# A change to a kernel

A Trainium2 kernel in Tile. Each change is traced through the code before it is run; then its result is given, and at the end why.

## The inputs

From the reference program:

~~~python
D_MODEL = 1024
BATCH = 1
SEQ = 2048
DEPTH = 1
D_MIX = D_MODEL
D_GLA = D_MIX // 2
D_MLA = D_MIX - D_GLA
GLA_HEADS = 4
GLA_DV = D_GLA // GLA_HEADS
GLA_DK = GLA_DV // 2
GLA_QK = GLA_HEADS * GLA_DK
GLA_GATE_RANK = 16
GLA_TAU = 16.0
GLA_CHUNK = 64
MLA_HEADS = 4
MLA_DV = D_MLA // MLA_HEADS
MLA_D_NOPE = 128
MLA_D_ROPE = 64
MLA_Q_RANK = 256
MLA_KV_RANK = 128
ROPE_THETA = 10000.0
Q_BLOCK = 128
RMS_EPS = 1e-6
LN_EPS = 1e-5
DEEPNORM_ALPHA = (2.0 * DEPTH) ** 0.25
DEEPNORM_BETA = (8.0 * DEPTH) ** -0.25
IN_SPLITS = (GLA_QK, GLA_QK, D_GLA, D_GLA, GLA_GATE_RANK, GLA_GATE_RANK,
             MLA_Q_RANK, MLA_KV_RANK, MLA_D_ROPE, D_MLA)
IN_COLS = sum(IN_SPLITS)
kernel_name = "hymba_gla_mla_deepnorm_encoder"
~~~

The reference program's inputs, by name, type and shape:

~~~text
x: float32 [1, 2048, 1024]
positions: int32 [1, 2048]
w_in: float32 [1, 1024, 2528]
gla_wg2_fwd: float32 [1, 16, 256]
gla_bg_fwd: float32 [1, 256]
gla_wg2_bwd: float32 [1, 16, 256]
gla_bg_bwd: float32 [1, 256]
gla_norm_g: float32 [1, 128]
mla_q_norm_g: float32 [1, 256]
mla_w_uq: float32 [1, 256, 768]
mla_kv_norm_g: float32 [1, 128]
mla_w_ukv: float32 [1, 128, 1024]
w_out: float32 [1, 1024, 1024]
ln_g: float32 [1, 1024]
ln_b: float32 [1, 1024]
~~~

## The kernel

This version passes the check below. Parts that the changes do not touch are left out, as marked.

~~~python
import math
from contextlib import ExitStack, contextmanager
import numpy as np
import concourse.bass as bass
import concourse.tile as tile
from concourse import mybir
F32 = mybir.dt.float32
F32R = mybir.dt.float32r
I32 = mybir.dt.int32
AF = mybir.ActivationFunctionType
ALU = mybir.AluOpType
AX = mybir.AxisListType
PSUM = bass.MemoryType.PSUM
DRAM = bass.MemoryType.DRAM
P = 128
S = 2048
D = 1024
NK = D // P
NCH = S // P
H = 4
# ... lines 21 to 49 left out
intra.2 kt.2 v1.3 v1.3 x.4 state.1 state.2 ipa.3 intra.2 intra.2 ipg.3 z.3 ipg.3 state.2 state.2 z.3 ipg.3
bst.2 z.3 bst.2 ipg.3 z.3 state.2 sums.3 sums.3 v3.3 sums.3 v3.3 gs.3 gs.3 sums.3 av.2 sums.3 state.2 sums.3
av.2 av.2 gs.3 cw.3 gs.3
"""
STEPS_A = {(0, 4): [("q", "prev"), ("k", "prev")], (1, 4): [("kt", "prev"), ("lrT", "cur")],
           (1, 7): [("z", "cur"), ("cw", "cur"), ("intra", "prev")], (2, 3): [("state", "prev")],
           (3, 3): [("av", "prev")]}
STEPS_A_LAST = {**STEPS_A, (1, 6): [("z", "cur"), ("cw", "cur")], (1, 7): [("intra", "prev")]}
ENGINES = tuple(getattr(mybir.EngineType, n) for n in ("PE", "Activation", "DVE", "Pool", "SP"))
LATE_ORDER = ENGINES[1], ENGINES[3], ENGINES[4]
RND = 1.5 * 2.0 ** 23
SUM_DVE = (0, 1, 2, 5)
SUM_POOL = (3, 4, 6, 7)
PLACE = dict(
    copy=0.73,
    max=1.21,
    sub=(9.47, 8.65, 7.39, 7.37, 7.49, 6.63, 6.95, 7.44),
    exp=(10.18, 9.95, 7.63, 9.15, 8.26, 9.12, 7.84, 8.01),
    hi=(10.39, 10.41, 9.81, 10.32, 9.82, 10.74, 10.53, 10.47),
    lo=(11.99, 11.22, 11.21, 12.62, 11.98, 11.51, 10.87, 10.63),
    pv=(12.35, 12.1, 11.89, 12.65, 12.27, 12.25, 12.14, 11.45),
    acc=(12.45, 11.78, 12.32, 0, 10.57, 11.24, 10.03, 9.22),
    acc0=10.78,
    tmax=1.26,
    rmax=1.27,
    bmax=1.48,
    tot=11.2,
    tsum=12.04,
    rcp=13.55,
    keep=14.21,
    oh=12.34,
    ol=12.99,
    y=16.55,
    yc=16.9,
)
PLACE_LAST = dict(
    max=(1.21,) * 7 + (0.72,),
    copy=(0.73,) * 7 + (1.0,),
    sub=(9.67, 8.74, 8.38, 6.77, 10.45, 3.53, 9.53, 5.55),
    exp=(10.14, 9.35, 10.49, 8.31, 13.01, 14.59, 17.1, 18.05),
    hi=(10.43, 11.83, 12.21, 14.39, 15.18, 22.96, 28.7, 34.03),
    lo=(15.35, 16.07, 20.38, 20.41, 24.45, 25.82, 33.5, 36.25),
    pv=(16.29, 16.53, 21.45, 24.62, 26.22, 30.32, 41.89, 43.83),
    acc=(11.54, 13.81, 13.58, 13.82, 21.36, 25.57, 30.56, 39.92),
)
PRE_W, PRE_BLOCK = 4, 9
PLACE_OUT = dict(
    hi0=(-26.0, -16.05, -6.97, 34.17),
    lo0=(-23.84, -12.96, -6.1, 40.96),
    gate=(-20.72, -12.46, -4.41, 43.92),
    hi1=(-19.28, -11.15, 1.03, 47.74),
    lo1=(-16.82, -9.22, 22.19, 48.77),
    pre_hi=1.22,
    pre_lo=3.57,
    w_hi=0.74,
    w_step=6.49,
    w_lo=4.26,
    part=(1.05, 2.03, 5.45, 8.05, 10.24, 17.37, 21.96, 27.24),
    whole=(24.99, 55.73),
    sum=(38.16, 49.19),
)
SETUP_C = ("lset", "u15", "u14", "wS", "wH", "wL", "pb0", "wa0", "wh0", "wl0", "pb1", "wa1", "wh1", "wl1")
# ... lines 112 to 119 stand in the diff
    ipb=(-0.014, 0.701),
    ipc=(0.026, 0.723),
    ipd=(0.056, 0.811),
    Ob=(0.141, 0.861),
# ... lines 124 to 133 stand in the diff
    rml=(0.352, 0.993),
    cq=(0.519, 1.042),
    ckv=(0.513, 1.1),
    vh=(0.732, 1.218),
    krsh=(0.45, 0.972),
    cqTh=(0.624, 1.184),
# ... lines 140 to 148 stand in the diff
    ssm=(0.277, 0.958),
    rmd=(0.401, 1.006),
    krf=(0.208, 0.848),
    cqTl=(0.758, 1.284),
    ckvTl=(0.687, 1.321),
    qrf=(0.853, 1.411),
    qrTl=(1.25, 1.687),
    xl=(-0.154, 0.109),
# ... lines 157 to 164 stand in the diff
    qrfa=(0.95, 1.459),
    lS=(-0.504, 0.261),
    lq=(-0.391, -0.03),
# ... lines 168 to 174 stand in the diff
    gm3=0.837,
    gm4=0.845,
    sgm=1.17,
    pq=1.435,
    qah=1.501,
    qal=1.59,
    sqa=1.629,
    sqr=1.869,
    lset=-1.3,
    u15=-0.21,
    u14=0.25,
    wS=-0.163,
    wH=0.341,
    wL=0.47,
    pb0=-0.328,
    wa0=0.287,
    wh0=0.516,
    wl0=0.654,
    pb1=-0.256,
    wa1=-0.068,
    wh1=0.165,
    wl1=0.556,
)
PLACE_C_FIRST = dict(
    ipa=(-1.874, 0.381),
    ipb=(-1.582, 0.655),
    ipc=(-0.643, 0.818),
    ipd=(-0.491, 0.847),
    Ob=(0.066, 0.896),
# ... lines 204 to 213 stand in the diff
    rml=(0.101, 0.976),
    cq=(0.33, 1.098),
    ckv=(0.414, 1.115),
    vh=(0.521, 1.151),
    krsh=(0.247, 0.988),
    cqTh=(0.547, 1.205),
# ... lines 220 to 228 stand in the diff
    ssm=(0.095, 0.913),
    rmd=(0.194, 1.009),
    krf=(-0.407, 0.869),
    cqTl=(0.579, 1.316),
    ckvTl=(0.54, 1.33),
    qrf=(0.968, 1.46),
    qrTl=(1.322, 1.703),
    xl=(1.031, 1.013),
# ... lines 237 to 244 stand in the diff
    qrfa=(1.04, 1.476),
    lS=(-1.12, -1.093),
    lq=(-1.8, 0.09),
# ... lines 248 to 254 stand in the diff
    gm3=0.82,
    gm4=0.83,
    sgm=1.056,
    pq=1.431,
    qah=1.57,
    qal=1.599,
    sqa=1.706,
    sqr=1.92,
)
PLACE_C_LAST = dict(
    ipa=(-0.123, 0.104),
    ipb=(-0.04, 0.303),
    ipc=(-0.004, 0.42),
    ipd=(0.042, 0.445),
    Ob=(0.0, 0.299),
# ... lines 270 to 279 stand in the diff
    rml=(0.162, 0.878),
    cq=(0.463, 1.041),
    ckv=(0.35, 1.075),
    vh=(0.865, 1.252),
    krsh=(0.33, 0.782),
    cqTh=(0.52, 1.143),
# ... lines 286 to 294 stand in the diff
    ssm=(0.103, 0.733),
    rmd=(0.254, 1.022),
    krf=(0.139, 0.6),
    cqTl=(0.598, 1.211),
    ckvTl=(0.88, 1.703),
    qrf=(0.795, 1.556),
    qrTl=(1.081, 2.186),
    xl=(-0.244, 0.3),
# ... lines 303 to 310 stand in the diff
    qrfa=(0.871, 2.029),
    lS=(-0.721, -0.203),
    lq=(-0.287, -0.357),
# ... lines 314 to 320 stand in the diff
    gm3=1.859,
    gm4=1.953,
    sgm=2.042,
    pq=1.525,
    qah=1.948,
    qal=2.911,
    sqa=3.492,
    sqr=3.147,
)
def _trunc(v, bits):
    m, e = math.frexp(v)
    h = math.ldexp(math.floor(m * 2 ** bits), e - bits)
    return h, v - h
class K:
    def __init__(self, tc, ins, out):
        self.tc, self.nc, self.ins, self.out = tc, tc.nc, ins, out
        self.ulate = []
        self.parts = {}
    def hi(self, dst, src, eng="act"):
        nc = self.nc
        if eng == "act":
            return nc.scalar.activation(dst, src, AF.Copy).ins
        else:
            return nc.vector.tensor_copy(dst, src).ins
    def lo(self, dst, src, hi, eng="dve"):
        e = self.nc.vector if eng == "dve" else self.nc.gpsimd
        return e.tensor_tensor(dst, src, hi.bitcast(F32), ALU.subtract).ins
    def after(self, *ins):
        s = ExitStack()
        for i in ins:
            s.enter_context(self.tc.issue_after(i))
        return s
    @contextmanager
    def in_order(self, last, engines=None):
        traced = self.nc.cur_bb.bb.instructions
        end = traced[-1]
        yield
        n = next(k for k in reversed(range(len(traced))) if traced[k] is end) + 1
        for i in traced[n:]:
            if i.engine in (engines or ENGINES):
                if i.engine in last:
                    self.tc.add_manual_dep(i, last[i.engine].name, mybir.DependencyInfo(
                        mybir.DependencyClass.NoSync, mybir.DependencyReason.DATA), reason="in_order")
                last[i.engine] = i
    @contextmanager
    def part(self, name):
        traced = self.nc.cur_bb.bb.instructions
        end = traced[-1]
        yield
        n = next(k for k in reversed(range(len(traced))) if traced[k] is end) + 1
        for i in traced[n:]:
            self.parts.setdefault((i.engine, name), []).append(i)
    def merge(self, engine, names):
        prev = None
        for n in names.split():
            i = self.parts[engine, n].pop(0)
            if prev is not None:
                self.tc.add_manual_dep(i, prev.name, mybir.DependencyInfo(
                    mybir.DependencyClass.NoSync, mybir.DependencyReason.DATA), reason="in_order")
            prev = i
        return prev
    def mm3(self, out, ah, al, bh, bl, start=True, stop=True):
        mm = self.nc.tensor.matmul
        mm(out, ah, bh, start=start, stop=False)
        mm(out, ah, bl, start=False, stop=False)
        mm(out, al, bh, start=False, stop=stop)
    def rsqrt_a(self, pool, u, n, name, ps=None):
# ... lines 388 to 394 left out
        nc.scalar.activation(y, l, AF.Exp, scale=-0.5)
        return u, y, t, w, r
    def rsqrt_b(self, u, y, t, w, r):
# ... lines 398 to 400 left out
        nc.vector.tensor_scalar(t, w, -0.5, 1.5, ALU.mult, ALU.add)
# ... lines 402 to 413 left out
    def load_ws(self, pool, srcs, ncols, tag, on_pool=(), high_first=False):
        names = lambda p: [f"{tag}{p}{k}" for k in range(NK)]
        raw = [pool.tile([P, ncols], F32, tag=tag, name=n) for n in names("r")]
        for r, src in zip(raw, srcs):
# ... lines 418 to 421 left out
        if high_first:
            for h, r in zip(wh, raw):
                self.hi(h, r)
        for k, n in enumerate(names("l")):
            wl = pool.tile([P, ncols], F32R, tag=tag, name=n)
            if not high_first:
                self.hi(wh[k], raw[k])
            self.lo(wl, raw[k], wh[k], "pool" if k in on_pool else "dve")
# ... lines 430 to 450 left out
    def run(self):
        tc, nc, ins = self.tc, self.nc, self.ins
        with ExitStack() as top:
            cp = top.enter_context(tc.tile_pool(name="const", bufs=1))
            self.cp = cp
            dp = top.enter_context(tc.tile_pool(name="scr", bufs=1, space=DRAM))
# ... lines 457 to 463 left out
            self.oa_s = [dp.tile([P, H, P], F32, name=f"oa_s{c}") for c in range(NCH)]
# ... lines 465 to 467 left out
            ident = cp.tile([P, P], F32, name="ident")
            self.ident = ident
            self.gkv_c = cp.tile([P, 1], F32, name="gkv_c")
            self.gn_c = cp.tile([P, 1], F32, name="gn_c")
# ... lines 472 to 474 left out
            self.gp, self.ip, self.tr = pspool("gp"), pspool("ip"), pspool("tr")
# ... lines 476 to 481 left out
            self.xab = wgs.enter_context(tc.tile_pool(name="xab", bufs=2, side="right"))
# ... lines 483 to 492 left out
            rp = top.enter_context(tc.tile_pool(name="res", bufs=1, side="right", reuse_waits="tile"))
            self.ckvT_h = rp.tile([P, NKT, P], F32R, name="ckvT_h")
            self.ckvT_l = rp.tile([P, NKT, P], F32R, name="ckvT_l")
            self.kr = rp.tile([P, NKT, P], F32R, name="krs")
            self.vh = rp.tile([P, NKT, P], F32R, name="vh")
            self.vl = rp.tile([P, NKT, P], F32R, name="vl")
# ... lines 499 to 501 left out
            self.wof = top.enter_context(tc.tile_pool(name="wof", bufs=PRE_W, side="right", reuse_waits="tile"))
            self.attention()
    def rope_angles(self, pos_i, pos_f, invf, hpi):
# ... lines 505 to 510 left out
        def nround(mod):
            V.tensor_scalar(n, A, 1.0 / mod, RND, ALU.mult, ALU.add)
            V.tensor_scalar(n, n, RND, None, ALU.subtract)
        def take(dst, c):
            V.scalar_tensor_tensor(dst, n, -c, dst, ALU.mult, ALU.add)
# ... lines 516 to 535 left out
        V.tensor_tensor(A, A, r2, ALU.add)
# ... lines 537 to 547 left out
    def rope_tables(self, hpi):
# ... lines 549 to 551 left out
        keep(nc.scalar.activation(self.cos, self.cos, AF.Sin, scale=-1.0, bias=hpi))
        keep(nc.scalar.preload_act_table_set(EXP_LN))
        V.tensor_scalar(self.sin[:, :, 0, :], self.sin[:, :, 1, :], -1.0, None, ALU.mult)
    def sweep_a(self):
        tc, nc, ins, cp = self.tc, self.nc, self.ins, self.cp
        with ExitStack() as ctx:
            wp = ctx.enter_context(tc.tile_pool(name="wa", bufs=1, reuse_waits="tile"))
            xp, ip, tr, gp = self.xab, self.ip, self.tr, self.gp
# ... lines 560 to 575 left out
            with tc.tile_pool(name="sta", bufs=1, reuse_waits="tile") as sta:
# ... lines 577 to 581 left out
                for g, (_, n) in enumerate(A_GROUPS):
# ... lines 583 to 599 left out
                    if g == 1:
                        nc.sync.dma_start(self.ident, ins["ident"])
                nc.sync.dma_start(wgf, ins["wg"])
                with self.in_order(worder):
                    self.hi(wgh, wgf[:, :H * P])
                    nc.vector.scalar_tensor_tensor(wg.rearrange("p h d -> p (h d)"), wgh.bitcast(F32),
                                                   wgf[:, H * P:], wgf[:, :H * P], ALU.mult, ALU.add)
# ... lines 607 to 612 left out
            cst = dict(Sb=Sb, mask=mask, rmask=rmask, wg=wg, g1=g1, tr=tr, gp=gp)
# ... lines 614 to 635 left out
            for k, raw in enumerate(self.wgr):
                nc.sync.dma_start(raw, ins["wB"][k, :, 0:512])
# ... lines 638 to 675 left out
    def products(self, d, g, after=lambda g, k: None):
# ... lines 677 to 679 left out
        if i == 0 and g == 2:
            pt = self.gp.tile([P, 1024], F32, tag="gp", name=f"ipa{c}_{g}")
# ... lines 682 to 691 left out
        if i == 0 or i > 3:
            for n in ((("lr", "qx"), ("ql", "kx", "v1"), ("kl", "v3")) if i else (("lr",), ("q2", "k2", "v1"), ("v3",)))[g]:
# ... lines 694 to 716 left out
    def turn(self, d, n, src):
        t = d["g1"].tile([P, H, 2, 32], F32, tag=f"{n}x", name=f"{n}x_{d['c']}")
        self.nc.vector.transpose(t.rearrange("p h a t -> p (h a t)"), src)
        dst = self.qk_s["qk".index(n)][d["c"]].rearrange("(a r) h (b t) -> b r h a t", a=2, b=4)
        for b in range(4):
            self.nc.sync.dma_start(dst[b], t[32 * b:32 * b + 32])
# ... lines 723 to 766 left out
    def gate_products(self, c, xh, xl, pool):
        tag = "gp" if pool is self.gp else "ip"
        pg = self.pg = pool.tile([P, 2, 512] if tag == "gp" else [P, 1, 512], F32, tag=tag, name=f"ipg{c}")[:, 0]
# ... lines 770 to 800 left out
    def ga_lrT(self, d):
        nc, c = self.nc, d["c"]
        tp = d["tr"].tile([P, 512], F32, tag="tr", name=f"lrT{c}")
        nc.tensor.transpose(tp[:98, :P], d["lr"].bitcast(F32), self.ident)
# ... lines 805 to 808 left out
    def ga_z(self, d):
        nc, c = self.nc, d["c"]
        V, Ac = nc.vector, nc.scalar
        z = d["tr"].tile([P, 512], F32, tag="tr", name=f"z{c}")
# ... lines 813 to 819 left out
        Ac.activation(za, za, AF.Exp, scale=-1.0)
# ... lines 821 to 827 left out
    def ga_sums(self, d):
# ... lines 829 to 831 left out
        f2 = lambda t: t.rearrange("p h t -> p (h t)")
        V.tensor_tensor_scan(f2(b)[0:64], f2(rmask)[0:64], f2(za)[0:64], 0.0, ALU.mult, ALU.add)
        yield
        V.tensor_tensor_scan(f2(b)[64:128, ::-1], f2(rmask)[64:128, ::-1], f2(za)[64:128, ::-1],
                             0.0, ALU.mult, ALU.add)
# ... lines 837 to 848 left out
        Ac.activation(E2, b, AF.Exp, scale=-TAU_INV)
        yield
        Ac.activation(b, b, AF.Exp, scale=TAU_INV)
        yield
    def ga_cw(self, d):
        self.nc.scalar.activation(self.cw[:, d["c"]], d["cl"], AF.Exp, scale=TAU_INV)
        yield
    def ga_q(self, d):
        nc, c = self.nc, d["c"]
        qT = d.get("qT")
        if qT is None:
            qT = d["tr"].tile([P, H, P], F32, tag="tr", name=f"qT{c}")
            for h in range(H):
                nc.tensor.transpose(qT[:, h], d["q2"][:, h].rearrange("p a d -> p (a d)"), self.ident)
# ... lines 863 to 867 left out
    def ga_k(self, d):
        nc, c = self.nc, d["c"]
        kT = d.get("kT")
        if kT is None:
            kT = d["tr"].tile([P, H, P], F32, tag="tr", name=f"kT{c}")
            for h in range(H):
                nc.tensor.transpose(kT[:, h], d["k2"][:, h].rearrange("p a d -> p (a d)"), self.ident)
# ... lines 875 to 878 left out
    def ga_kt(self, d):
        nc, c = self.nc, d["c"]
        kt = d["tr"].tile([P, H, P], F32, tag="tr", name=f"kt{c}")
        for h in range(H):
            nc.tensor.transpose(kt[:, h], d["kd"][:, h], self.ident)
# ... lines 884 to 887 left out
    def ga_intra(self, d):
        nc, c = self.nc, d["c"]
        Ap = d["gp"].tile([P, 2, H, P], F32, tag="gp", name=f"Ap{c}")
# ... lines 891 to 895 left out
        nc.scalar.activation(At, Ap[:, 1], AF.Copy)
# ... lines 897 to 899 left out
    def ga_av(self, d):
        nc, c = self.nc, d["c"]
        Op = d["gp"].tile([P, 2, H, P], F32, tag="gp", name=f"Op{c}")[:, 0]
# ... lines 903 to 906 left out
        nc.scalar.activation(oi, Op, AF.Copy)
        self.store(c).dma_start(self.oi_s[c], oi.rearrange("p h t -> p (h t)"))
        yield
    def ga_state(self, d):
        nc, c = self.nc, d["c"]
        Sb, cw = d["Sb"], self.cw[:, c]
        lo, up = slice(0, 64), slice(64, 128)
        Up = d["gp"].tile([P, 2, H, P], F32, tag="gp", name=f"Up{c}")[:, 0]
# ... lines 915 to 925 left out
        if c > 0:
            nc.gpsimd.tensor_tensor(Sb[up], Sb[up], Us[up], ALU.add)
        yield
    def ga_bst(self, d):
        nc, c, Sb, cw = self.nc, d["c"], d["Sb"], self.cw[:, d["c"]]
        up = slice(64, 128)
        f2 = lambda t: t.rearrange("p h t -> p (h t)")[up]
        col = lambda j: cw[up, j, :, None].to_broadcast([64, H, P])
        if c == NCH - 1:
            nc.sync.dma_start(self.su_s[c][up], f2(Sb))
# ... lines 936 to 939 left out
        self.store(c).dma_start(self.su_s[c][up], f2(Sm))
# ... lines 941 to 944 left out
    def late_gates(self):
# ... lines 946 to 966 left out
        self.late_gate(NCH - 2, *self.xlate[1], self.gp)
# ... lines 968 to 973 left out
    def sweep_c(self):
        with ExitStack() as ctx:
            self.w1 = ctx.enter_context(self.tc.tile_pool(name="wk2", bufs=1, reuse_waits="tile"))
            self.sm = ctx.enter_context(self.tc.tile_pool(name="smc", bufs=2, reuse_waits="tile"))
# ... lines 978 to 981 left out
            Sf = self.w1.tile([64, H, P], F32, tag="Sf", name="Sf", bufs=2)
# ... lines 983 to 997 left out
            for d in chunks:
                for n in range(4):
                    put("ip" + "abcd"[n], d["st"], self.c_ip, d, n, j=d["j"])
                for n in CHUNK_C:
                    if (d["st"] or n not in FETCH_C) and (d["c"] < NCH - 1 or n not in ("Sf1", "Sf2")):
# ... lines 1003 to 1007 left out
    def su_lset(self):
        nc, ins, w1 = self.nc, self.ins, self.w1
        self.gq = self.bc.tile([P, 2], F32, name="gq")
        self.gkv_b = w1.tile([P, H, P], F32, tag="oT", name="gkv_b")[:, 0]
        t1 = w1.tile([P, 2, 512], F32, tag="qa", name="wkr")
        self.wkT = t1[:, 0].rearrange("p (h l) -> p h l", h=H)
        self.wqr = t1[:, 1].rearrange("p (c d) -> p c d", c=2)
        self.wqT = w1.tile([P, H, 256], F32, tag="gm", name="wqT")
        for t, n in ((self.gq, "gq_col"), (self.gkv_b, "gkv_bc"), (self.wqr, "wqr"), (self.wkT, "wkT"),
                     (self.wqT, "wqT"), (self.gkv_c, "gkv_col"), (self.gn_c, "gn_col")):
# ... lines 1018 to 1023 left out
    def su_wS(self):
        nc, gq, wqr = self.nc, self.gq, self.wqr
        nc.scalar.activation(gq, gq, AF.Copy, scale=QK_SCALE)
        for ct in range(2):
            nc.scalar.activation(wqr[:, ct], wqr[:, ct], AF.Copy, scale=gq[:, ct:ct + 1])
# ... lines 1029 to 1032 left out
    def absorb_w(self, ct):
        pa = self.pa = self.tr.tile([P, H, P], F32, tag="tr", name=f"pabs{ct}")
# ... lines 1035 to 1037 left out
    def scale_w(self, ct):
        wa = self.w1.tile([P, H, P], F32, tag=f"qrT{'hl'[ct]}", name=f"wabs{ct}")
# ... lines 1040 to 1050 left out
    def c_pz(self, s, n):
        last = s["st"] == NCH // 2 - 1
        if n == 0:
            s["pz"] = self.gp.tile([P, H, 256], F32, tag="gp", name=f"pz{s['st']}")
# ... lines 1055 to 1066 left out
    def c_gm1(self, s):
        s["gm"] = self.w1.tile([P, H, 256], F32, tag="gm", name=f"gm{s['st']}")
        self.nc.scalar.activation(s["gm"], s["pz"], AF.Exp, scale=-1.0)
    def c_gm2(self, s):
        self.nc.scalar.activation(s["gm"], s["gm"], AF.Ln, bias=1.0)
    def c_gm3(self, s):
        self.nc.scalar.activation(s["gm"], s["gm"], AF.Exp, scale=-1.0)
# ... lines 1074 to 1080 left out
    def c_pq(self, s):
        pq = s["pq"] = self.gp.tile([P, H, 256], F32, tag="gp", name=f"pq{s['st']}")
        f2 = lambda t, ct: t[:, ct].rearrange("p a t -> p (a t)")
        for h in range(H):
            for ct in range(2):
                self.mm3(pq[:, h], self.wabs_h[:, ct, h], self.wabs_l[:, ct, h], f2(s["cqT_h"], ct), f2(s["cqT_l"], ct),
                         start=(ct == 0), stop=(ct == 1))
    def c_qah(self, s):
        s["qh"] = self.w1.tile([P, H, 256], F32R, tag="qa", name=f"qah{s['st']}")
        self.hi(s["qh"], s["pq"])
    def c_qal(self, s):
        s["ql"] = self.w1.tile([P, H, 256], F32R, tag="gm", name=f"qal{s['st']}")
        self.lo(s["ql"], s["pq"], s["qh"])
    def c_sqa(self, s):
        b, qs = self.of_step(s)
        for t, dst in zip((s["qh"], s["ql"]), self.qa_s[b]):
            self.nc.sync.dma_start(dst[:, :, qs], t.bitcast(F32))
    def c_sqr(self, s):
        b, qs = self.of_step(s)
        for t, dst in zip(s["qrT"], self.qr_s[b]):
            for pr in range(2):
                self.nc.sync.dma_start(dst[2 * pr:2 * pr + 2, :, qs].rearrange("h d t -> (h d) t"),
# ... lines 1103 to 1119 left out
    def c_sqm(self, d):
        sq = self.w1.tile([P, 256], F32, tag="sqm", name=f"sqm{d['c']}")
        ss = d["ssm"] = self.sm.tile([P, 2], F32, tag="ssm", name=f"ssm{d['c']}")
        Ac = self.nc.scalar
        Ac.activation(sq, d["pm"][:, 0:256], AF.Square, accum_out=ss[:, 0:1])
        Ac.activation(sq[:, 0:P], d["pm"][:, 256:384], AF.Square, accum_out=ss[:, 1:2])
    def c_ssm(self, d):
        for i, n in ((0, 256), (1, 128)):
            ss = d["ssm"][:, i:i + 1]
            self.nc.vector.tensor_scalar(ss, ss, 1.0 / n, RMS_EPS, ALU.mult, ALU.add)
# ... lines 1130 to 1133 left out
    def c_cq(self, d):
        d["cq"] = self.w1.tile([P, 256], F32, tag="cq", name=f"cq{d['c']}")
        self.nc.scalar.activation(d["cq"], d["pm"][:, 0:256], AF.Copy, scale=d["rm"][:, 0:1])
    def c_ckv(self, d):
        d["ckv"] = self.w1.tile([P, P], F32, tag="ckv", name=f"ckv{d['c']}")
        self.nc.scalar.activation(d["ckv"], d["pm"][:, 256:384], AF.Copy, scale=d["rm"][:, 1:2])
    def c_krf(self, d):
        d["kr"] = self.w1.tile([P, 1, 64], F32, tag="krf", name=f"krf{d['c']}")
        d["krt"] = self.rope(d["kr"], d["pm"][:, 384:448].rearrange("p (h d) -> p h d", h=1), d["c"], 1)
    def c_krfa(self, d):
        self.nc.gpsimd.tensor_tensor(d["kr"], d["kr"], d["krt"], ALU.add)
    def c_krsh(self, d):
        d["krs"] = self.w1.tile([P, 2, 64], F32R, tag="krs", name=f"krs{d['c']}")
# ... lines 1147 to 1152 left out
        self.lo(self.vl[:, d["c"]], d["ckv"], self.vh[:, d["c"]], "pool")
    def c_tm(self, d):
        tp = d["tm"] = self.tr.tile([P, 4, P], F32, tag="tr", name=f"tm{d['c']}")
        for i, src in enumerate((d["cq"][:, 0:P], d["cq"][:, P:2 * P], d["ckv"],
                                 d["krs"].rearrange("p a d -> p (a d)").bitcast(F32))):
            self.nc.tensor.transpose(tp[:, i], src, self.ident)
    def c_cqTh(self, d):
        s = d["step"]
        if "cqT_h" not in s:
            for p in "hl":
                s[f"cqT_{p}"] = self.w1.tile([P, 2, 2, P], F32R, tag=f"cqT_{p}", name=f"cqT_{p}{d['st']}")
        self.hi(s["cqT_h"][:, :, d["j"]], d["tm"][:, 0:2])
    def c_cqTl(self, d):
        s, j = d["step"], d["j"]
        self.lo(s["cqT_l"][:, :, j], d["tm"][:, 0:2], s["cqT_h"][:, :, j])
    def c_ckvTh(self, d):
        self.hi(self.ckvT_h[:, d["c"]], d["tm"][:, 2])
    def c_ckvTl(self, d):
        self.lo(self.ckvT_l[:, d["c"]], d["tm"][:, 2], self.ckvT_h[:, d["c"]])
    def c_krT(self, d):
        self.hi(self.kr[:, d["c"]], d["tm"][:, 3])
    def c_pqr(self, d):
        pq = d["pqr"] = self.tr.tile([P, 512], F32, tag="tr", name=f"pqr{d['c']}")
        s, j = d["step"], d["j"]
        for ct in range(2):
            self.mm3(pq[:, :256], s["cqT_h"][:, ct, j], s["cqT_l"][:, ct, j], self.wqr_h[:, ct], self.wqr_l[:, ct],
                     start=(ct == 0), stop=(ct == 1))
    def c_qrf(self, d):
        d["qr"] = self.w1.tile([P, H, 64], F32, tag="qrf", name=f"qrf{d['c']}")
        d["qrt"] = self.rope(d["qr"], d["pqr"][:, :256].rearrange("p (h d) -> p h d", h=H), d["c"], H)
    def c_qrfa(self, d):
        self.nc.gpsimd.tensor_tensor(d["qr"], d["qr"], d["qrt"], ALU.add)
    def c_tq(self, d):
        tq = d["tq"] = self.tr.tile([P, 4, P], F32, tag="tr", name=f"tq{d['c']}")
        for pr in range(2):
            self.nc.tensor.transpose(tq[:, pr], d["qr"][:, 2 * pr:2 * pr + 2].rearrange("p h d -> p (h d)"), self.ident)
    def c_qrTh(self, d):
        s = d["step"]
        if "qrT" not in s:
            s["qrT"] = [self.w1.tile([P, 2, 2, P], F32R, tag=f"qrT{p}", name=f"qrT{p}{d['st']}") for p in "hl"]
        self.hi(s["qrT"][0][:, :, d["j"]], d["tq"][:, 0:2])
    def c_qrTl(self, d):
        qrT, j = d["step"]["qrT"], d["j"]
        self.lo(qrT[1][:, :, j], d["tq"][:, 0:2], qrT[0][:, :, j])
    def gl_load(self, d, tag, src):
        d[tag] = self.wl.tile([P, H, P], F32, tag=tag, name=f"{tag}{d['c']}", bufs=3 if tag == "ub" else 2)
        self.nc.sync.dma_start(d[tag].rearrange("p h t -> p (h t)"), src[d["c"]])
    def c_lS(self, d):
        self.gl_load(d, "SU", self.su_s)
    def c_lq(self, d):
        self.gl_load(d, "qdb", self.qd_s)
    def c_lo(self, d):
        self.gl_load(d, "oib", self.oi_s)
    def c_lu(self, d):
        self.gl_load(d, "ub", self.u_s)
    def c_Sf1(self, d):
        d["Sf"], self.Sf = self.Sf, self.w1.tile([64, H, P], F32, tag="Sf", name=f"Sf{d['c']}", bufs=2)
        cw = self.cw[0:64, d["c"]]
        self.nc.gpsimd.tensor_tensor(self.Sf, d["Sf"], cw[:, 2, :, None].to_broadcast([64, H, P]), ALU.mult)
    def c_Sf2(self, d):
        self.nc.gpsimd.tensor_tensor(self.Sf, self.Sf, d["SU"][0:64], ALU.add)
    def c_M(self, d):
# ... lines 1215 to 1240 stand in the diff
        d["og"] = self.w1.tile([P, H, P], F32, tag="og", name=f"og{d['c']}", bufs=2)
        self.nc.scalar.activation(d["og"], d["Ob"], AF.Square)
    def c_ss(self, d):
        V = self.nc.vector
        ss = d["ss"] = self.sm.tile([P, H], F32, tag="ss", name=f"ss{d['c']}")
        V.tensor_reduce(d["rp"][:, :H], d["og"], AX.X, ALU.add)
        V.tensor_scalar(ss, d["rp"][:, :H], 1.0 / P, RMS_EPS, ALU.mult, ALU.add)
    def c_rgl(self, d):
        d["rg"] = self.rsqrt_a(self.sm, d["ss"], H, f"rg{d['c']}", d["rp"][:, H:])
    def c_rgd(self, d):
        d["rg"] = self.rsqrt_b(*d["rg"])
    def c_og(self, d):
# ... lines 1253 to 1267 stand in the diff
        s4 = src.rearrange("p h (a d) -> p h a d", a=2)
        cos = self.cos[:, c, None, :].to_broadcast([P, 2 * n, 32])
        V.tensor_tensor(dst.rearrange("p h (a d) -> p (h a) d", a=2),
                        src.rearrange("p h (a d) -> p (h a) d", a=2), cos, ALU.mult)
        sin = self.sin[:, c]
        for a in range(2):
            V.tensor_tensor(t[:, :, a], s4[:, :, 1 - a], sin[:, None, a].to_broadcast([P, n, 32]), ALU.mult)
        return t.rearrange("p h a d -> p h (a d)")
    def silu(self, pool, g, shape, tag, name):
        nc = self.nc
        t = self.sl = pool.tile(shape, F32, tag=tag, name=f"{tag}{name}", bufs=3 if tag == "ub" else 1)
        nc.scalar.activation(t, g, AF.Exp, scale=-1.0)
        yield 0
        nc.scalar.activation(t, t, AF.Ln, bias=1.0)
        yield 1
        nc.scalar.activation(t, t, AF.Exp, scale=-1.0)
        yield 2
        nc.vector.tensor_tensor(t, g, t, ALU.mult)
        yield 3
    def attention(self):
        tc, nc = self.tc, self.nc
        mm = nc.tensor.matmul
        V, G, Ac = nc.vector, nc.gpsimd, nc.scalar
        NP = NKT // 2
        with ExitStack() as ctx:
            qp = self.wz
            sp = ctx.enter_context(tc.tile_pool(name="sp", bufs=NP + 4, reuse_waits="tile"))
            bp = ctx.enter_context(tc.tile_pool(name="bp", bufs=2, reuse_waits="tile"))
            bs = ctx.enter_context(tc.tile_pool(name="bs", bufs=2, reuse_waits="tile"))
            bank = lambda n, bufs=1: ctx.enter_context(tc.tile_pool(name=n, bufs=bufs, space=PSUM, reuse_waits="tile"))
            pM, pO, pX, pA, pS = bank("pM"), bank("pO"), bank("pX"), bank("pA"), bank("pS", 2)
            blocks = [(h, b) for b in range(NQB) for h in range(H)]
            nb = len(blocks)
            stt = [dict(s=[None] * NP) for _ in blocks]
            def fetch(i):
                h, b = blocks[i]
                q = stt[i]["q"] = []
                for p, src in zip("hl", self.qa_s[b]):
                    q.append(qp.tile([P, QB], F32R, tag="wz", name=f"q{p}{i}"))
                    nc.sync.dma_start(q[-1].bitcast(F32), src[:, h])
                for p, src in zip("hl", self.qr_s[b]):
                    q.append(qp.tile([P, QB], F32R, tag="wz", name=f"r{p}{i}"))
                    for r in (slice(0, 64), slice(64, 128)):
                        nc.sync.dma_start(q[-1][r].bitcast(F32), src[h])
            def scores(i, j):
                d = stt[i]
                qh, ql, rh, rl = d["q"]
                ps = d["ps", j] = pS.tile([P, 2, QB], F32, tag="pS", name=f"pS{i}_{j}")
                for e in range(2):
                    kh, kl, kr = (t[:, 2 * j + e] for t in (self.ckvT_h, self.ckvT_l, self.kr))
                    mm(ps[:, e], kh, qh, start=True, stop=False)
                    mm(ps[:, e], kh, ql, start=False, stop=False)
                    mm(ps[:, e], kl, qh, start=False, stop=False)
                    mm(ps[:, e], kr, rh, start=False, stop=False)
                    mm(ps[:, e], kr, rl, start=False, stop=True)
            def copy(i, j):
                d = stt[i]
                d["s"][j] = sp.tile([P, 2, QB], F32, tag="s", name=f"s{i}_{j}")
                Ac.activation(d["s"][j], d["ps", j], AF.Copy)
            def smax(i, j):
                d = stt[i]
                s = d["s"][j]
# ... lines 1330 to 1337 left out
            def tmax(i):
                d = stt[i]
                d["x"] = pX.tile([P, 4, P], F32, tag="x", name=f"mx{i}")
                for e in range(4):
                    nc.tensor.transpose(d["x"][:, e], d["rm"][:, e * P:(e + 1) * P], self.ident)
# ... lines 1343 to 1346 left out
            def bmax(i):
                d = stt[i]
                d["mb"] = pM.tile([P, QB], F32, tag="mb", name=f"mb{i}")
                for e in range(4):
                    nc.tensor.transpose(d["mb"][:, e * P:(e + 1) * P], d["mc"][:, e:e + 1].to_broadcast([P, P]),
                                        self.ident)
# ... lines 1353 to 1367 left out
            def acc0(i):
                d = stt[i]
                d["ap"] = pA.tile([P, QB], F32, tag="ap", name=f"ap{i}")
                Ac.activation(d["ap"], d["s"][SUM_DVE[0]][:, 0], AF.Copy)
            def acc(i, j):
                d = stt[i]
                s = d["s"][j]
                if j in SUM_DVE or i == nb - 1:
                    for e in range(2):
                        if j != SUM_DVE[0] or e:
                            V.tensor_tensor(d["ap"], d["ap"], s[:, e], ALU.add)
                elif j == SUM_POOL[1]:
                    d["as"] = self.keep.tile([P, 2, QB], F32, tag="acc", name=f"acc{i}")
                    G.tensor_tensor(d["as"], d["s"][SUM_POOL[0]], s, ALU.add)
                else:
                    G.tensor_tensor(d["as"], d["as"], s, ALU.add)
# ... lines 1384 to 1392 left out
            def tot(i):
# ... lines 1394 to 1398 left out
                V.tensor_tensor(d["ap"], d["ap"], d["as"][:, 1], ALU.add)
                V.tensor_tensor(d["as"][:, 0], d["ap"], d["as"][:, 0], ALU.add)
# ... lines 1401 to 1403 left out
            def tsum(i):
                d = stt[i]
                d["x"] = close(i, [P, 4, P], f"sx{i}", (pA, "ap"))
                for e in range(4):
                    nc.tensor.transpose(d["x"][:, e], d["as"][:, 0, e * P:(e + 1) * P], self.ident)
            def rcp(i):
                d = stt[i]
                rc = bs.tile([P, 4], F32, tag="rc", name=f"rc{i}")
                V.tensor_reduce(rc, d["x"], AX.X, ALU.add)
# ... lines 1413 to 1417 left out
            def turn(i):
                d = stt[i]
                t = pA.tile([P, QB], F32, tag="ap", name=f"rt{i}")
                nc.tensor.transpose(t[0:4, 0:P], d["rc"], self.ident)
                d["rt"] = t[0:4, 0:P]
            def rows(i):
                h, b = blocks[i]
                rr = bs.tile([4, P], F32, tag="rm", name=f"rt{i}", bufs=1)
                Ac.activation(rr, stt[i]["rt"], AF.Copy)
# ... lines 1427 to 1441 left out
            def yc(i):
                h, b = blocks[i]
                t = bp.tile([P, QB], F32, tag="ofl", name=f"yc{i}", bufs=1)
                Ac.activation(t, stt[i]["y"], AF.Copy)
# ... lines 1446 to 1452 left out
            Ac.activation(wv, wv, AF.Copy, scale=self.gkv_c[:, 0:1])
# ... lines 1454 to 1508 left out
            last = {}
            for _, _, fn, a in sorted(todo, key=lambda e: e[:2]):
                with self.in_order(last):
                    fn(*a)
            late = dict(last)
            fixed = lambda: self.in_order(late, LATE_ORDER)
            rest = {c: o for c, o in enumerate(first)}
            def load(c):
                if c < NCH:
                    rest[c] = dict(c=c)
                    op.load(rest[c])
            def split(c):
                if c < NCH:
                    op.hi(rest[c], 0)
                    op.lo(rest[c], 0)
                    op.gate(rest[c])
                    op.hi(rest[c], 1)
                    op.lo(rest[c], 1)
            with fixed():
                load(4)
                for c in (2, 3):
                    op.load_res(rest[c])
                load(5)
                split(4)
                load(6)
                op.load_res(rest[4])
                for c in (0, 1):
                    op.finish(rest[c])
                split(5)
                load(7)
                op.load_res(rest[5])
                for c in (2, 3):
                    op.residual(rest[c], 0)
                    op.residual(rest[c], 1)
                    op.finish(rest[c])
            for c in range(4, NCH):
                with fixed():
                    split(c + 2)
                    load(c + 4)
                    if 4 < c < NCH - 1:
                        op.load_res(rest[c + 1])
                    op.product(rest[c])
                    op.finish(rest[c])
                with self.after(*last.values()), fixed():
                    for f in {4: (tot, oh, ol), 5: (tsum, rcp), 7: (turn, y, rows, yc)}.get(c, ()):
                        f(nb - 1)
                    if c == 6:
                        turn(nb - 2)
                        rows(nb - 2)
class OutProj:
    def __init__(self, kern, ctx, qp, bp, sp, ps, pa, pb, pc, pd):
        self.k, self.nc, self.qp, self.bp, self.sp, self.ps = kern, kern.nc, qp, bp, sp, ps
        self.single = (pa, "mb"), (pb, "x"), (pc, "o"), (pd, "ap")
        self.sm = ctx.enter_context(kern.tc.tile_pool(name="smo", bufs=2, reuse_waits="tile"))
        self.raw, self.W, self.gr = {}, {}, {}
    def slot(self, name, dt=F32):
        return self.sp.tile([P, 2, 512], dt, tag="s", name=name)
    def fetch_w(self, k):
        self.raw[k] = self.k.wof.tile([P, D], F32, tag="raw", name=f"wof{k}", bufs=1)
        self.nc.sync.dma_start(self.raw[k], self.k.ins["wO"][k])
    def w_tile(self, p, k):
        if k < PRE_W:
            return self.k.wof.tile([P, D], F32R, tag=f"w{p}", name=f"wo{p}{k}")
# ... lines 1572 to 1577 stand in the diff
        wh, = self.W[k]
        wl = self.w_tile("l", k)
        self.k.lo(wl, self.raw[k], wh, "pool")
        self.W[k] = wh, wl
    def load_ln(self):
        self.ln = [self.slot(n) for n in ("lng", "lnb")]
        for t, n in zip(self.ln, ("ln_g", "ln_b")):
            self.nc.sync.dma_start(t, self.k.ins[n].rearrange("p (a d) -> p a d", a=2))
    def load(self, o):
        kern, nc, c = self.k, self.nc, o["c"]
        b, cs = c // 4, slice((c % 4) * P, (c % 4 + 1) * P)
        of = o["of"] = kern.xfp.tile([P, 2, 4, P], F32, tag="xf", name=f"of{c}")
        if c < 4:
            gr = kern.xfp.tile([P, 2, 4, P], F32, tag="xf", name=f"gr{c}")
        else:
            gr = self.gr[c % 2] = self.gr.get(c % 2) or self.slot(f"gr{c}").rearrange("p a (b d) -> p a b d", b=4)
        o["gr"] = gr
        nc.sync.dma_start(of[:, 0], kern.oa_s[c])
        nc.sync.dma_start(gr[:, 0], kern.gm_s[b][:, :, cs])
        nc.sync.dma_start(gr[:, 1], kern.r_s[b][:, :, cs].to_broadcast([P, 4, P]))
        nc.sync.dma_start(of[:, 1], kern.ob_s[b][:, :, cs])
        o["oh"], o["ol"] = [], []
    def gate(self, o):
        of, gr = o["of"], o["gr"]
        for n in range(2):
            self.nc.gpsimd.tensor_tensor(of[:, 1], of[:, 1], gr[:, n], ALU.mult)
    def hi(self, o, j):
        o["oh"].append(self.qp.tile([P, 4, P], F32R, tag="wz", name=f"oh{o['c']}_{j}"))
        self.k.hi(o["oh"][j], o["of"][:, j])
    def lo(self, o, j):
        o["ol"].append(self.qp.tile([P, 4, P], F32R, tag="wz", name=f"ol{o['c']}_{j}"))
        self.k.lo(o["ol"][j], o["of"][:, j], o["oh"][j], "pool")
    def load_res(self, o):
        c = o["c"]
        o["xr"] = self.bp.tile([P, 2, 512], F32, tag="pl", name=f"xr{c}", bufs=3)
        self.nc.sync.dma_start(o["xr"], self.k.ins["x"][c * P:(c + 1) * P].rearrange("p (a d) -> p a d", a=2))
    def banks(self, o):
        c = o["c"]
        if c < 2 or c % 2:
            ps = self.ps.tile([P, 2, 512], F32, tag="pS", name=f"po{c}")
            return [ps[:, 0], ps[:, 1]]
        return [p.tile([P, 512], F32, tag=t, name=f"p{t}{c}") for p, t in self.single[:2]]
    def part(self, o, k, ns=(0, 1)):
        wh, wl = self.W[k]
        if "ps" not in o:
            o["ps"] = self.banks(o)
        for n in ns:
            self.k.mm3(o["ps"][n], o["oh"][k // 4][:, k % 4], o["ol"][k // 4][:, k % 4], wh[:, n * 512:(n + 1) * 512],
                       wl[:, n * 512:(n + 1) * 512], start=(k == 0), stop=(k == NK - 1))
    def product(self, o):
        if o["c"] == NCH - 1:
            return self.last_product(o)
        for n in range(2):
            for k in range(NK):
                self.part(o, k, (n,))
            if o["c"] % 2 == 0:
                self.residual(o, n)
        if o["c"] % 2:
            self.residual(o, 0)
            self.residual(o, 1)
    def last_product(self, o):
        c = o["c"]
        tiles = [self.ps.tile([P, 2, 512], F32, tag="pS", name=f"po{c}")[:, 0]]
# ... lines 1641 to 1643 left out
        f2 = lambda t: t.rearrange("p a d -> p (a d)")
        for i, cs in enumerate((slice(0, 512), slice(512, 768), slice(768, 1024))):
# ... lines 1646 to 1650 left out
            rr = f2(o["rr"])[:, cs]
            self.nc.vector.scalar_tensor_tensor(rr, f2(o["xr"])[:, cs], ALPHA, ps, ALU.mult, ALU.add)
            self.nc.vector.bn_stats(o["bn"][:, i], rr)
    def residual(self, o, n):
# ... lines 1655 to 1659 left out
        nc.vector.scalar_tensor_tensor(rr, o["xr"][:, n], ALPHA, o["ps"][n], ALU.mult, ALU.add)
        nc.vector.bn_stats(o["bn"][:, n], rr)
    def finish(self, o):
# ... lines 1663 to 1668 left out
        V.tensor_scalar(u, mv[:, 1:2], LN_EPS, None, ALU.add)
# ... lines 1670 to 1672 left out
        for n in range(2):
            V.scalar_tensor_tensor(rr[:, n], rr[:, n], rs, self.ln[1][:, n], ALU.mult, ALU.add)
            nc.sync.dma_start(kern.out[c * P:(c + 1) * P, n * 512:(n + 1) * 512], rr[:, n])
def layouts(inputs):
# ... lines 1677 to 1714 left out
    a["ident"] = np.eye(P, dtype=np.float32)
# ... lines 1716 to 1737 left out
~~~

## The check

Each version is built for the chip and then run in the instruction-level simulator with its race detector on. The run must end, and the outputs must be finite and agree with the reference within bounds. A version can fail by a data race, a semaphore race, a deadlock, NaN or inf, wrong values, a read of memory that it has not written, or a refusal by the build. The simulator fills memory that was never written with NaN and refuses most reads of bytes that still belong to an earlier tile. Tile gives a tile its slot at its first write; tiles of one tag take their slots in the order in which the code first writes them, while other ready work may be reordered; a deadlock over slots is found when the kernel is built. The race detector takes semaphore waits and drains, with what follows from them, as order. Queue order serves between TensorE's matmuls and transposes, except in the row-tile case below; on another engine it does not order a compute instruction's write after an earlier compute instruction's read, whatever the distance. It also counts as data races, when nothing orders them, two engines on one PSUM bank and 32-partition quadrant, reads included; two matmuls from different row tiles of one tiling mode into one bank and quadrant; and two Pool instructions in which different Q7 cores both read or both write the same 16 partitions, the cores being counted from each operand's start partition. A wait on an engine's compute instruction covers its earlier compute instructions. Most reads of SBUF or PSUM bytes last written under another tensor's name are refused, padding included.

## Change 1, to the kernel above

~~~diff
--- before.py
+++ after.py
@@ -112,8 +112,8 @@
 STEP_C = ("gm1", "gm2", "gm3", "gm4", "sgm", "pq", "qah", "qal", "sqa", "sqr")
 CHUNK_C = ("lx", "xh", "xl", "lS", "lq", "lo", "lu", "sqm", "ssm", "rml", "rmd", "cq", "ckv", "krf", "krfa",
     "krsh", "krsl", "vh", "vl", "tm", "cqTh", "cqTl", "ckvTh", "ckvTl", "krT", "pqr", "qrf", "qrfa",
-    "tq", "qrTh", "qrTl", "Sf1", "Sf2", "M", "qhb", "qlb", "MMh", "MMl", "Ob", "oia", "oib", "sqO",
-    "ss", "rgl", "rgd", "og", "ot", "oT", "soT")
+    "tq", "qrTh", "qrTl", "Sf1", "Sf2", "M", "Ob", "oib", "sqO",
+    "ss", "rgl", "rgd", "og", "oT", "soT")
 FETCH_C = ("lx", "xh", "xl")
 PLACE_C = dict(
     ipa=(-0.08, 0.695),
@@ -124,10 +124,7 @@
     tm=(0.532, 1.152),
     pqr=(0.849, 1.355),
     tq=(1.06, 1.482),
-    ot=(0.926, 1.312),
     xh=(-0.19, -0.054),
-    qhb=(-0.048, 0.321),
-    MMh=(-0.034, 0.412),
     sqO=(0.272, 0.988),
     rgl=(0.283, 1.029),
     sqm=(0.14, 0.858),
@@ -140,9 +137,8 @@
     ckvTh=(0.64, 1.277),
     krT=(0.848, 1.233),
     qrTh=(1.16, 1.587),
-    oT=(0.998, 1.347),
+    oT=(0.392, 1.103),
     oib=(0.24, 0.881),
-    oia=(0.235, 0.863),
     ss=(0.278, 1.005),
     rgd=(0.359, 1.067),
     og=(0.391, 1.102),
@@ -157,8 +153,6 @@
     M=(-0.337, 0.299),
     Sf1=(-0.582, 0.202),
     Sf2=(-0.48, 0.285),
-    qlb=(-0.043, 0.428),
-    MMl=(0.004, 0.597),
     krfa=(0.262, 0.862),
     krsl=(0.456, 1.044),
     vl=(0.859, 1.227),
@@ -168,7 +162,7 @@
     lo=(-0.5, 0.357),
     lu=(0.098, 0.639),
     lx=(-0.578, -0.186),
-    soT=(1.119, 1.736),
+    soT=(0.6, 1.3),
     pz=(0.25, 0.306, 0.318, 0.429, 0.527, 0.531, 0.557, 0.559),
     gm1=0.823,
     gm2=0.832,
@@ -204,10 +198,7 @@
     tm=(0.445, 1.143),
     pqr=(0.716, 1.336),
     tq=(1.11, 1.512),
-    ot=(1.009, 1.378),
     xh=(-0.3, 1.403),
-    qhb=(-0.513, 0.421),
-    MMh=(-0.164, 0.444),
     sqO=(0.469, 0.999),
     rgl=(0.603, 1.027),
     sqm=(0.073, 0.865),
@@ -220,9 +211,8 @@
     ckvTh=(0.483, 1.183),
     krT=(0.871, 1.252),
     qrTh=(1.276, 1.598),
-    oT=(1.14, 1.433),
+    oT=(0.805, 1.172),
     oib=(0.459, 0.956),
-    oia=(0.316, 0.899),
     ss=(0.596, 1.015),
     rgd=(0.636, 1.064),
     og=(0.804, 1.171),
@@ -237,8 +227,6 @@
     M=(-0.426, 0.04),
     Sf1=(-1.303, -0.0225),
     Sf2=(-0.613, -0.022),
-    qlb=(-0.023, 0.63),
-    MMl=(-0.109, 0.558),
     krfa=(-0.119, 0.94),
     krsl=(0.252, 1.09),
     vl=(0.627, 1.365),
@@ -248,7 +236,7 @@
     lo=(-0.452, -1.813),
     lu=(0.24, -0.036),
     lx=(-3.463, 0.129),
-    soT=(1.342, 1.538),
+    soT=(0.95, 1.3),
     pz=(-0.249, -0.195, -0.111, -0.018, 0.405, 0.452, 0.485, 0.622),
     gm1=0.643,
     gm2=0.815,
@@ -270,10 +258,7 @@
     tm=(0.495, 1.083),
     pqr=(0.749, 1.284),
     tq=(0.919, 2.161),
-    ot=(0.915, 1.082),
     xh=(-0.262, -0.109),
-    qhb=(-0.096, 0.079),
-    MMh=(-0.13, 0.094),
     sqO=(0.15, 0.374),
     rgl=(0.229, 0.457),
     sqm=(0.101, 0.657),
@@ -286,9 +271,8 @@
     ckvTh=(0.714, 1.558),
     krT=(0.677, 1.11),
     qrTh=(1.065, 2.174),
-    oT=(1.011, 1.153),
+    oT=(0.337, 0.509),
     oib=(0.063, 0.366),
-    oia=(0.01, 0.311),
     ss=(0.166, 0.454),
     rgd=(0.332, 0.461),
     og=(0.336, 0.508),
@@ -303,8 +287,6 @@
     M=(-0.531, -0.11),
     Sf1=(-0.688, -1.423),
     Sf2=(-0.624, 1.82),
-    qlb=(-0.062, 0.166),
-    MMl=(-0.068, 0.195),
     krfa=(0.255, 0.636),
     krsl=(0.395, 0.879),
     vl=(0.968, 2.242),
@@ -314,7 +296,7 @@
     lo=(-0.124, 0.045),
     lu=(0.281, 0.47),
     lx=(-0.48, -0.573),
-    soT=(1.09, 2.304),
+    soT=(0.5, 1.2),
     pz=(0.572, 0.578, 0.707, 0.845, 0.918, 1.023, 1.1, 1.22),
     gm1=1.309,
     gm2=1.608,
@@ -1215,26 +1197,11 @@
         cw = self.cw[0:64, d["c"]]
         self.nc.gpsimd.tensor_tensor(d["SU"][0:64], d.get("Sf", self.Sf), cw[:, 0, :, None].to_broadcast([64, H, P]),
                                      ALU.mult)
-    def c_qhb(self, d):
-        d["qh"] = self.w1.tile([P, H, P], F32R, tag="qhb", name=f"qhb{d['c']}")
-        self.hi(d["qh"], d["qdb"])
-    def c_qlb(self, d):
-        d["ql"] = self.w1.tile([P, H, P], F32R, tag="qlb", name=f"qlb{d['c']}")
-        self.lo(d["ql"], d["qdb"], d["qh"], "pool")
-    def c_MMh(self, d):
-        d["MM"] = self.w1.tile([P, 2, H, P], F32R, tag="MMb", name=f"MMb{d['c']}")
-        self.hi(d["MM"][:, 0], d["SU"])
-    def c_MMl(self, d):
-        self.lo(d["MM"][:, 1], d["SU"], d["MM"][:, 0], "pool")
     def c_Ob(self, d):
-        mm = self.nc.tensor.matmul
-        t = self.gp.tile([P, H, 2, P], F32, tag="gp", name=f"Ob{d['c']}")
-        d["Ob"], d["Ob1"], d["rp"] = t[:, :, 0], t[:, :, 1], t[:, 0, 1]
+        t = self.gp.tile([P, 2, H, P], F32, tag="gp", name=f"Ob{d['c']}")
+        d["Ob"], d["rp"] = t[:, 0], t[:, 1, 0]
         for h in range(H):
-            mm(t[:, h], d["qh"][:, h], d["MM"][:, :, h], start=True, stop=False)
-            mm(t[:, h, 0], d["ql"][:, h], d["MM"][:, 0, h], start=False, stop=True)
-    def c_oia(self, d):
-        self.nc.vector.tensor_tensor(d["oib"], d["Ob1"], d["oib"], ALU.add)
+            self.nc.tensor.matmul(t[:, 0, h], d["qdb"][:, h], d["SU"][:, h], start=True, stop=True)
     def c_oib(self, d):
         self.nc.vector.tensor_tensor(d["Ob"], d["Ob"], d["oib"], ALU.add)
     def c_sqO(self, d):
@@ -1253,15 +1220,15 @@
         for h in range(H):
             self.nc.vector.scalar_tensor_tensor(d["og"][:, h], d["Ob"][:, h], d["rg"][:, h:h + 1], d["ub"][:, h],
                                                 ALU.mult, ALU.mult)
-    def c_ot(self, d):
-        d["ot"] = self.tr.tile([P, H, P], F32, tag="tr", name=f"ot{d['c']}")
-        for h in range(H):
-            self.nc.tensor.transpose(d["ot"][:, h], d["og"][:, h], self.ident)
     def c_oT(self, d):
+        f2 = lambda t: t.rearrange("p h t -> p (h t)")
         d["oT"] = self.w1.tile([P, H, P], F32, tag="oT", name=f"oT{d['c']}")
-        self.nc.scalar.activation(d["oT"], d["ot"], AF.Copy, scale=self.gn_c[:, 0:1])
+        self.nc.vector.transpose(f2(d["oT"]), f2(d["og"]))
     def c_soT(self, d):
-        self.nc.sync.dma_start(self.oa_s[d["c"]], d["oT"])
+        t = d["oT"].rearrange("p h (a t) -> p h a t", a=4)
+        dst = self.oa_s[d["c"]].rearrange("(a r) h (b t) -> b r h a t", a=4, b=4)
+        for b in range(4):
+            self.nc.sync.dma_start(dst[b], t[32 * b:32 * b + 32])
     def rope(self, dst, src, c, n):
         V = self.nc.vector
         t = self.w1.tile([P, n, 2, 32], F32, tag=f"rope{n}", name=f"rope{n}_{c}")
@@ -1572,6 +1539,8 @@
         return self.slot(f"wo{p}{k}", F32R).rearrange("p a d -> p (a d)")
     def split_hi(self, k):
         wh = self.w_tile("h", k)
+        if k < NK // 2:
+            self.nc.scalar.activation(self.raw[k], self.raw[k], AF.Copy, scale=self.k.gn_c[:, 0:1])
         self.k.hi(wh, self.raw[k])
         self.W[k] = wh,
     def split_lo(self, k):
~~~

### Trace

1. The hunks in the diff's order.
 - `CHUNK_C` loses qhb, qlb, MMh, MMl, oia and ot.
 - `PLACE_C`, `PLACE_C_FIRST` and `PLACE_C_LAST` lose those keys and move oT and soT earlier.
 - `c_qhb`, `c_qlb`, `c_MMh`, `c_MMl` and `c_oia` go, and with them the w1 tags qhb, qlb and MMb.
 - `c_Ob` becomes one F32 matmul per head from `qdb` and `SU` into a gp tile laid out `[P, 2, H, P]`; `rp` becomes `t[:, 1, 0]`.
 - `c_ot` and its tr tile go. `c_oT` becomes a VectorE transpose from `og` to `oT`.
 - `c_soT` becomes four DMAs into `oa_s[c]`.
 - `split_hi` scales `raw[k]` by `gn_c` for k < 4.

2. The product. Formerly qh·(MMh, MMl) plus ql·MMh, with Ob1 added through oia. Now `matmul(t[:, 0, h], d["qdb"][:, h], d["SU"][:, h], start=True, stop=True)`. Contraction is over 128 partitions, stationary is 128 columns, and the output is 128 fp32 columns. Both operands are F32 in SBUF, one dtype, and the output is PSUM F32. The removed Ob1 was only the low part of the same product, so dropping oia loses no term. The sum `Ob + oib` still has one PSUM input and one SBUF input.

3. Banks. The tile is 2·4·128·4 = 4096 bytes, two banks. `t[:, 0]` spans bytes 0 to 2047, bank 0; `rp` starts at 2048, bank 1. Does `start=True` on head 1 destroy head 0? The Trainium skill's PSUM page says such a matmul clears bits, not data. Each group is a single matmul into its own 128 columns, so nothing accumulates later. Heads 0 to 3 survive.

4. Is `rp` read unwritten, now that no matmul fills bank 1? `V.tensor_reduce(d["rp"][:, :H], d["og"], ...)` writes columns 0 to 3 before `tensor_scalar` reads them. Columns from H on go to `rsqrt_a` as scratch. Its first lines are left out; its visible Exp writes `y` from `l`. Formerly those bytes held Ob1 products, useless as input to a reciprocal root, so correct code there had to write them first. Nothing printed reads them early.

5. Who writes `SU` and `qdb` before Ob? lS and lq load all 128 partitions, and `c_M` rewrites `SU[0:64]` in place. M against Ob: normal -0.337 < 0.141 and 0.299 < 0.861; first -0.426 < 0.066 and 0.04 < 0.896; last -0.531 < 0.0 and -0.11 < 0.299. lq precedes in all three as well: -0.391/-0.03, -1.8/0.09, -0.287/-0.357. The Pool-to-PE wait is Tile's.

6. `SU` and `qdb` have `bufs=2`, and their last reader is now Ob instead of MMl and qlb. Can the rings lock?
 Between normal steps, next lS at 0.496 and 1.261 follows Ob at 0.141 and 0.861; next lq at 0.609 and 0.97 follows too. After the first step, 0.97 follows Ob at 0.896.
 Into the last step, counted from step 6: lS falls at 0.279 and 0.797, lq at 0.713 (j=0) and 0.643 (j=1). The lq at 0.643 takes the slot freed by Ob at 0.141. The one at 0.713 needs the slot of step 6, j=1, which Ob frees at 0.861. lS at 0.797 needs that same Ob.

7. So step 6 does find loads traced ahead of the reader that frees their slot. Is there a cycle? It would need Ob(6, j=1) to depend on an SP instruction after 0.713. Its operands were loaded at lS 0.261 and lq -0.03, with M at 0.299. PE work before it is ipd at 0.811 and pqr at 0.849, fed by earlier loads: lx for step 7 sits at 0.427 and 0.52. sqa of step 5 at 0.629, which frees the gm slots, is also before 0.713. On Pool, M of step 7, j=1 at 0.89 may wait for lS; before it come krfa at 0.862 and M of j=0 at 0.469. Behind the stalled SP come lS 0.797, sqr 0.869 and lo 0.876, none feeding Ob. SP waits and Ob proceeds: a stall without a printed cycle.

8. The transpose. The Trainium skill's VectorE page says the DVE transposes independent 32×32 blocks. With token 32b+t, head h, feature 32a+r: `oT[32b+r, h, 32a+t] = og[32b+t, h, 32a+r]`. The store views `oT` as p h a t, takes partitions 32b to 32b+31, and writes `oa_s[32a+r, h, 32b+t]`. For b=0 that covers tokens 0 to 31; b=2, 64 to 95; b=3, 96 to 127. Source and destination shapes are both [32, 4, 4, 32]. The result is feature-major, as the reader `of[:, 0]` expects. Source partitions step only in dim 0. All four DMAs together cover all of `oa_s[c]`, each element once.

9. Order and slots of `oT`. og/oT: 0.391/0.392, 1.102/1.103; 0.804/0.805, 1.171/1.172; 0.336/0.337, 0.508/0.509. Tag oT, one buffer: soT at 0.6 precedes oT at 1.103, and soT at 1.3 precedes the next oT at 1.392. First step: 0.95 before 1.172. Last: 7.3 before 7.337, and 0.5 before 0.509. The setup tile `gkv_b` shares the tag; printed setup places end at 0.654, before the first oT at 0.805. Slot and order both hold.

10. The scale. Was `gn_c` per feature, and does it reach the right rows? It scaled partitions of the transposed tile, i.e. feature d for every head. `part` uses `o["oh"][k // 4][:, k % 4]`, so k = 0..3 contracts `of[:, 0]`, the `oa_s` data, over feature partitions against `wO[k]` rows. Scaling row d of `wO[k]` by `gn_c[d]` is the same product. `gate` multiplies only `of[:, 1]`. k = 4 and 7 stay unscaled. ACT rewrites `raw[k]` in place before hi, and `split_lo` subtracts from the same scaled `raw[k]`, so high and low agree. `gn_c` lives in the top-level const pool and is still loaded in `su_lset`, before attention.

11. Removed blocks: the tr ring loses one tile per chunk and w1 loses three tags, so space shrinks. Printed code has no remaining use of `d["ot"]`, `d["MM"]` or `Ob1`. The four stores to `oa_s` and its later load are ordered by Tile's tracking of the DRAM tile.

12. Weighing. No printed line gives wrong values or a race. The riskiest new access is the longer hold of `SU` and `qdb` into the last step; it closes because Ob at 0.861 takes its operands from loads at 0.261 and -0.03, ahead of the stalled SP entries. The remaining doubt is slot order in left-out placement code. The forecast is a pass.

Verdict before the run: it passes the check (chance of passing: 82 in 100).

### Result

The version passed the check. It also gave the right result on a Trainium2 chip.

## Why change 1 passed

A near version deadlocked:

~~~text
DeadlockException: Deadlock detected!
Tile oT4_4795 (needed by I-4796, InstStreamTranspose from kernel.py::1226) is waiting for a slot of tag 'oT' of pool 'wk2' (bufs=1); all of that tag's slots are held by oT3_4678.
If the tiles on a line above must be live at the same time, raise bufs= for their tag or give some of them another tag.
  line 1704, in kernel: build(nc, arrays)
  line 1697, in build: with tile.TileContext(nc) as tc:
~~~

From that version to this one:

~~~diff
--- before.py
+++ after.py
@@ -163,5 +163,5 @@
     lu=(0.098, 0.639),
     lx=(-0.578, -0.186),
-    soT=(1.119, 1.736),
+    soT=(0.6, 1.3),
     pz=(0.25, 0.306, 0.318, 0.429, 0.527, 0.531, 0.557, 0.559),
     gm1=0.823,
@@ -237,5 +237,5 @@
     lu=(0.24, -0.036),
     lx=(-3.463, 0.129),
-    soT=(1.342, 1.538),
+    soT=(0.95, 1.3),
     pz=(-0.249, -0.195, -0.111, -0.018, 0.405, 0.452, 0.485, 0.622),
     gm1=0.643,
@@ -297,5 +297,5 @@
     lu=(0.281, 0.47),
     lx=(-0.48, -0.573),
-    soT=(1.09, 2.304),
+    soT=(0.5, 1.2),
     pz=(0.572, 0.578, 0.707, 0.845, 0.918, 1.023, 1.1, 1.22),
     gm1=1.309,
~~~

The easiest place to break is the single `oT` slot of `wk2` (`bufs=1`). A chunk's transpose cannot take it until the four stores in `c_soT` have read the previous `oT`. The rule is in the message: "all of that tag's slots are held by oT3_4678".

In the near version the odd chunk's store stood at 1.736 within its step, and the next step's first transpose at 1.392. With two chunks per step, `oT3` is stored at 2.736 and `oT4` written at 2.392. A late store alone does not close a cycle: in the near version's first step `soT` at 1.342 also followed `oT` at 1.172, and the message names a later pair. The likely rest is this: `sqa` at 2.629 stands before that store on SP. It needs `qal` at 2.59, which stands behind the blocked `oT4` on VectorE.

`soT=(0.6, 1.3)` prevents it. The store of `oT3` comes at 2.3, before both `sqa` at 2.629 and `oT4` at 2.392. `soT=(0.95, 1.3)` and `soT=(0.5, 1.2)` keep the same order in the first and last steps. The values hold too: the VectorE page gives 32×32 block transposes, and the rearranged stores put the blocks in place. `gn_c` moves to the matching `wO` rows.

The trace in hindsight. The forecast was right. Step 9 decided it: it compared each `soT` with the next `oT` (1.3 before 1.392, 7.3 before 7.337, 0.95 before 1.172) on the very tag the near version's message names. Step 12 ranks `SU` and `qdb` as the riskiest access, though the near fault was on `oT`.

Step 7 is incomplete: "PE work before it is ipd at 0.811 and pqr at 0.849" leaves out `ipc` at 0.723, which also falls after the 0.713 load; its conclusion stands.

The pass settles that the later release of `SU` and `qdb` is no deadlock. It also settles the open doubts about `rsqrt_a`'s left-out scratch use (step 4) and the left-out placement code (step 12). The chip's right result bears out the values separately.

To carry over. When a change moves a tile's write earlier in a placed order with one slot for its tag, check that its last reader comes before the next write. If it does not, check whether that reader's queue first waits on work behind the blocked write.
